# A change to a kernel

A Trainium2 kernel in Tile. Each change is traced through the code before it is run; then its result is given, and at the end why.

## The inputs

From the reference program:

~~~python
D_MODEL = 1024
BATCH = 1
SEQ = 2048
DEPTH = 1
DEC_BATCH = 8
DEC_SEQ = 16
PAST_LEN = 512
CHUNK = 64
SGU_CHUNK = 128
SB_BLOCK = 128
MIX_WIDTH = D_MODEL
SGU_WIDTH = MIX_WIDTH // 2
SGU_HEADS = 4
SGU_HEAD_DIM = SGU_WIDTH // SGU_HEADS
SB_WIDTH = MIX_WIDTH - SGU_WIDTH
SB_HEADS = 8
SB_HEAD_DIM = SB_WIDTH // SB_HEADS
D_FF = ((8 * D_MODEL // 3 + 127) // 128) * 128
CONV_WIDTH = 3
IN_WIDTH = 2 * SGU_WIDTH + 3 * SB_WIDTH
EPS = 1e-6
kernel_name = "hybrid_sgu_stickbreak_convffn_step"
_drawn_inputs = setup_inputs
def setup_inputs(seed: int = 0) -> dict:
    key = jax.random.key(seed)
    ks = jax.random.split(key, 24)
    n = lambda i, shape, s=1.0: jax.random.normal(ks[i], shape, jnp.float32) * s
    gain = lambda i, width: 1.0 + n(i, (DEPTH, width), 0.1)
    return {
        "x_prompt": n(0, (BATCH, SEQ, D_MODEL)),
        "x_sample": n(1, (DEC_BATCH, DEC_SEQ, D_MODEL)),
        "cache_sb_k": n(2, (DEPTH, DEC_BATCH, PAST_LEN, SB_HEADS, SB_HEAD_DIM)),
        "cache_sb_v": n(3, (DEPTH, DEC_BATCH, PAST_LEN, SB_HEADS, SB_HEAD_DIM)),
        "cache_ffn_conv": n(4, (DEPTH, DEC_BATCH, CONV_WIDTH - 1, 2 * D_FF)),
        "w_in": n(5, (DEPTH, D_MODEL, IN_WIDTH), D_MODEL ** -0.5),
        "g_pre_mix": gain(6, D_MODEL),
        "ln_v_g": gain(7, SGU_WIDTH),
        "ln_v_b": n(8, (DEPTH, SGU_WIDTH), 0.01),
        "w_spatial": n(9, (DEPTH, SGU_HEADS, SGU_CHUNK, SGU_CHUNK), SGU_CHUNK ** -0.5),
        "b_spatial": 1.0 + n(10, (DEPTH, SGU_HEADS, SGU_CHUNK), 0.1),
        "g_out_a": gain(11, SGU_WIDTH),
        "g_out_b": gain(12, SB_WIDTH),
        "w_out": n(13, (DEPTH, MIX_WIDTH, D_MODEL), MIX_WIDTH ** -0.5),
        "g_post_mix": gain(14, D_MODEL),
        "g_pre_ffn": gain(15, D_MODEL),
        "w_up": n(16, (DEPTH, D_MODEL, 2 * D_FF), D_MODEL ** -0.5),
        "conv_w": n(17, (DEPTH, CONV_WIDTH, 2 * D_FF), CONV_WIDTH ** -0.5),
        "conv_b": n(18, (DEPTH, 2 * D_FF), 0.01),
        "w_down": n(19, (DEPTH, D_FF, D_MODEL), D_FF ** -0.5),
        "g_post_ffn": gain(20, D_MODEL),
    }
def setup_inputs(seed=0):
    import zlib
    import numpy as np
    out = dict(_drawn_inputs(seed))
    spreads = {}
    factors = {'ln_v_b': 5.926, 'conv_b': 6.788}
    for name, (base, spread) in spreads.items():
        noise = np.random.default_rng([zlib.crc32(name.encode()), seed]).standard_normal(out[name].shape)
        drawn = base * np.exp(spread * noise) if base else spread * noise
        out[name] = __import__('jax').numpy.asarray(drawn.astype(out[name].dtype))
    for name, factor in factors.items():
        out[name] = (out[name] * factor).astype(out[name].dtype)
    return out
~~~

## The kernel

This version passes the check below. Parts that the changes do not touch are left out, as marked.

~~~python
from contextlib import ExitStack
import concourse.bass as bass
import concourse.tile as tile
from concourse import mybir
from concourse._compat import with_exitstack
F32 = mybir.dt.float32
F32R = mybir.dt.float32r
AF = mybir.ActivationFunctionType
ALU = mybir.AluOpType
PSUM = bass.MemoryType.PSUM
DRAM = bass.MemoryType.DRAM
P = 128
D = 1024
KD = D // P
SEQ = 2048
NSAMP = 128
NB, NS = 8, 16
TOK = SEQ + NSAMP
NTT = TOK // P
SGW = 512
HEADS, HD = 8, 64
PAST = 512
DFF = 2816
NF = DFF // P
# ... lines 25 to 31 stand in the diff
C_GPM, C_GOM, C_GPF, C_GOF = 0, 8, 16, 24
C_GA, C_GB = 32, 36
C_CW = 40
C_CB = C_CW + 3 * 2 * NF
C_N = C_CB + 2 * NF
@with_exitstack
def hybrid_kernel(ctx: ExitStack, tc: tile.TileContext, a: dict):
    nc = tc.nc
    dma = nc.sync.dma_start
    loaded = []
    def load(out, in_):
        with ExitStack() as c:
            if loaded:
                c.enter_context(tc.issue_after(loaded[-1]))
            loaded.append(dma(out, in_).ins)
    cpool = ctx.enter_context(tc.tile_pool(name="const", bufs=1, reuse_waits="tile"))
    dpool = ctx.enter_context(tc.tile_pool(name="dram", bufs=1, space=DRAM))
    ident = cpool.tile([P, P], F32, name="ident")
    ones = cpool.tile([P, P], F32, name="ones")
    mhalf = cpool.tile([P, 8], F32, name="mhalf")
    cvec = cpool.tile([P, C_N], F32, name="cvec")
# ... lines 53 to 56 left out
    nc.vector.tensor_copy(onesr, ones)
    masks = cpool.tile([P, NS], F32, name="masks")
    warm = cpool.tile([P, 1], F32, name="warm")
# ... lines 60 to 65 stand in the diff
            for i, (c0, c1) in enumerate(zip(cuts, cuts[1:])):
                sh = list(shape)
                sh[axis] = c1 - c0
                self.t.append(dpool.tile(sh, dt, name=f"{name}{i}").bitcast(F32))
        def parts(self, c0, c1):
            out = []
            for t, b0, b1 in zip(self.t, self.cuts, self.cuts[1:]):
                lo, hi = max(b0, c0), min(b1, c1)
                if lo < hi:
                    ix = [slice(None)] * self.axis + [slice(lo - b0, hi - b0)]
                    out.append((t[tuple(ix)], lo - c0, hi - c0))
            return out
    LATE = [0, PIECES[-1][0], TOK]
# ... lines 79 to 85 stand in the diff
    chains = []
    def tick():
        for g in list(chains):
            if next(g, StopIteration) is StopIteration:
                chains.remove(g)
    def finish():
        while chains:
            tick()
    def store(out, in_, then=None, wait=1):
        def chain():
            for _ in range(wait):
                yield
            stores.append(dma(out, in_).ins)
            if then is not None:
                stored.add(then)
        chains.append(chain())
    stored, stores = set(), []
    def drive(jobs, ready=(), more=()):
        more, nxt = list(more), []
# ... lines 105 to 116 left out
    def split(pool, src, shape, tag, bufs=None):
        hi = pool.tile(shape, F32R, tag=tag + "hi", name=tag + "hi", bufs=bufs)
        lo = pool.tile(shape, F32R, tag=tag + "lo", name=tag + "lo", bufs=bufs)
# ... lines 120 to 122 left out
    def weights(src, keep=None, out=None):
        wpool = wpools[-1]
        n = src.shape[1]
        wr = wpool.tile([P, KD, P], F32, tag="wr", name="wr", bufs=2)[:, :n]
# ... lines 127 to 129 left out
        hi, lo = out
# ... lines 131 to 143 left out
    def rstd_chain(pool, pspool, key, acc, n, width, shared=None, w=None):
# ... lines 145 to 148 left out
        out = pspool.tile([P, 512], F32, tag="st" + key, name="rb", bufs=1)
# ... lines 150 to 163 left out
        parts = 2 if w else 1
# ... lines 165 to 182 left out
        acc = pool.tile([P, 182], F32, tag="sqa" + key, name="sqa", bufs=1)
        for k0 in range(0, nk, 4):
# ... lines 185 to 187 left out
        return (yield from rstd_chain(pool, pspool, key, acc, n, width, w=182))[1]
    def sq_step(pool, key, acc, src, first, n, eng=None):
        if first:
            nc.scalar.activation(acc[:, :n], src, AF.Square)
        else:
            sq = pool.tile([P, TAIL if key == "y" else 384], F32, tag="sq1" + key, name="sq1", bufs=2)
            nc.scalar.activation(sq[:, :n], src, AF.Square)
            (eng or nc.gpsimd).tensor_tensor(out=acc[:, :n], in0=acc[:, :n], in1=sq[:, :n], op=ALU.add)
    held = set()
    def lock(key):
        while key in held:
            yield
        held.add(key)
    def mm3(ps, whi, wlo, ahi, alo, start, stop):
        nc.tensor.matmul(ps, lhsT=whi, rhs=ahi, start=start, stop=False)
        nc.tensor.matmul(ps, lhsT=whi, rhs=alo, start=False, stop=False)
        nc.tensor.matmul(ps, lhsT=wlo, rhs=ahi, start=False, stop=stop)
    kqs = ExitStack()
    kq, first = [], {}
    def open_kq():
        kq.append(kqs.enter_context(tc.tile_pool(name="p2k", bufs=1, reuse_waits="tile", side="right")))
    def load_keys(t, h, part):
        src, o0, o1 = k_s[h // 2].parts(NSAMP, TOK)[part]
        for hl in range(2):
            load(t.bitcast(F32)[hl * 64:hl * 64 + 64, o0:o1], src[hl, (h % 2) * 64:(h % 2 + 1) * 64])
# ... lines 213 to 221 stand in the diff
                    src[:, (h % 2) * 64:(h % 2 + 1) * 64].rearrange("j p n -> p j n"))
        return t
    with ExitStack() as c1:
        one = c1.enter_context(tc.tile_pool(name="p1c", bufs=1, reuse_waits="tile"))
        two = c1.enter_context(tc.tile_pool(name="p1b", bufs=2, reuse_waits="tile"))
        gat = c1.enter_context(tc.tile_pool(name="p1g", bufs=2, reuse_waits="tile"))
        prep = ExitStack()
        pre = prep.enter_context(tc.tile_pool(name="p1x", bufs=3, reuse_waits="tile", side="right"))
        wpools.append(c1.enter_context(tc.tile_pool(name="w1", bufs=2, reuse_waits="tile")))
        late = c1.enter_context(tc.tile_pool(name="p1l", bufs=2, reuse_waits="tile"))
        ps1 = c1.enter_context(tc.tile_pool(name="p1ps", bufs=6, space=PSUM, reuse_waits="tile"))
        ps1s = c1.enter_context(tc.tile_pool(name="p1st", bufs=1, space=PSUM, reuse_waits="tile"))
        def prep_chain(pc, H):
# ... lines 235 to 239 left out
            for k0 in range(0, KD, 4):
# ... lines 241 to 251 left out
                sq_sum(pre, "p", acc, x[:, :, :n], k0 == 0, n)
                yield
# ... lines 254 to 282 stand in the diff
                        yield
                    fn()
                if len(H) < 4:
                    chains.append(chain())
                else:
                    fn()
            def feature(fw, evac):
                def run(w):
                    whi, wlo = w
                    ps = ps1.tile([P, 512], F32, tag="ps", name="psf")[:, :n]
                    for k in range(KD):
                        mm3(ps, whi[:, k], wlo[:, k], H[0][:, k, :n], H[1][:, k, :n], k == 0, k == KD - 1)
                        if k == 3:
                            tick()
                    evac(ps)
                return (lambda: weights(a["win_f"][fw])), run
            def token(which, evac):
                pss = []
                def fetch(k):
                    wk = gat.tile([P, 512], F32, tag="wk", name="wk", bufs=3)
                    load(wk, a["win_t"][which, k])
                    return split(gat, wk, [P, 512], "wk", bufs=3)
                def run(k, w):
                    whi, wlo = w
                    if k == 0:
                        pss.extend(ps1.tile([P, 512], F32, tag="ps", name="pst") for _ in range(ntile))
                    for i in range(ntile):
                        hi, lo = H[0][:, k, i * P:(i + 1) * P], H[1][:, k, i * P:(i + 1) * P]
                        nc.tensor.matmul(pss[i], lhsT=hi, rhs=whi, start=(k == 0), stop=False)
                        nc.tensor.matmul(pss[i], lhsT=hi, rhs=wlo, start=False, stop=False)
                        nc.tensor.matmul(pss[i], lhsT=lo, rhs=whi, start=False, stop=(k == KD - 1))
                    if k == KD - 1:
# ... lines 315 to 330 stand in the diff
                    bst = two.tile([P, 6], F32, tag="bst", name="bst")
                    nc.vector.bn_stats(out=bst, in_=vt)
# ... lines 333 to 336 left out
                    rs = two.tile([P, 1], F32, tag="rs", name="rs")
                    nc.gpsimd.tensor_tensor(out=rs, in0=ve, in1=mhalf[:, 0:1], op=ALU.pow)
                    yield
                    nc.vector.tensor_scalar(out=vt, in0=vt, scalar1=bag[:, 0:1], scalar2=rs[:, 0:1],
                                            op0=ALU.subtract, op1=ALU.mult)
# ... lines 342 to 349 stand in the diff
                vt = gat.tile([P, 512], F32, tag="vt", name="vt")
# ... lines 351 to 388 stand in the diff
                thl = late.tile([P, 2, 384], F32R, tag="thl", name="thl", bufs=3)[:, :, :n]
                if isq:
# ... lines 391 to 397 left out
                store((q_s if isq else k_s)[f].parts(c0, c0 + n)[0][0].rearrange("h p n -> p h n"),
                      thl.bitcast(F32), (ft, pi))
                if c0 == 0:
# ... lines 401 to 412 stand in the diff
        for pi in range(len(PIECES)):
            Hn = [] if pi + 1 < len(PIECES) else None
            jobs += piece_jobs(pi, H, Hn)
            if Hn is not None:
                H = Hn
        def early():
            while len(H) < 4:
                yield
            prep.close()
            open_kq()
            for g in (1, 0):
                first["K", g] = key_tile(g)
# ... lines 425 to 432 stand in the diff
            yield
            yield
# ... lines 435 to 442 stand in the diff
            tick()
        dma(ident, a["ident"])
        chains.append(load_consts())
# ... lines 446 to 556 stand in the diff
                if ("K", g) not in shared:
# ... lines 558 to 626 stand in the diff
        s0, n0, n1 = FBLK[fb]
        subs = [(o, min(182, n0 + n1 - o)) for o in range(0, n0 + n1, 182)]
# ... lines 629 to 641 left out
        nxt = fetch_x1(*subs[0])
# ... lines 643 to 659 left out
    ypool = ctx.enter_context(tc.tile_pool(name="y", bufs=1, reuse_waits="tile", side="right"))
    h2 = []
    with ExitStack() as c3:
        ains = [c3.enter_context(tc.tile_pool(name=f"p3a{i}", bufs=1, reuse_waits="tile")) for i in range(2)]
        two = c3.enter_context(tc.tile_pool(name="p3b", bufs=2, reuse_waits="tile"))
        ps3 = c3.enter_context(tc.tile_pool(name="p3ps", bufs=5, space=PSUM, reuse_waits="tile"))
        ps3s = c3.enter_context(tc.tile_pool(name="p3st", bufs=1, space=PSUM, reuse_waits="tile"))
        def mix_prep_chain(pi, A):
# ... lines 668 to 672 left out
            ob = []
            for f0, f1, pool in ((0, 3, ains[0]), (3, 4, two)):
                t = pool.tile([P, f1 - f0, 384], F32, tag="obr", name="ob", bufs=1)
                ob += [t[:, f, :n] for f in range(f1 - f0)]
# ... lines 677 to 683 stand in the diff
                sq_step(two, "x", acc, ob[f], f == 0, n, nc.vector)
            yield
# ... lines 686 to 697 left out
            def fetch(k):
                t = two.tile([P, 2, 384], F32, tag="x", name="x", bufs=3)
                (load if k < 6 else dma)(t[:, :, :n], a["xT"][:, k:k + 2, c0:c0 + n])
                x.append(t)
# ... lines 702 to 749 left out
                    st["sum"] = two.tile([P, 384], F32, tag="sumx", name="sumx")
# ... lines 751 to 753 left out
                ps = ps3.tile([P, 512], F32, tag="ps", name="psm")
# ... lines 755 to 777 left out
        jobs = []
# ... lines 779 to 784 left out
    with ExitStack() as c4:
        two = c4.enter_context(tc.tile_pool(name="p4b", bufs=2, reuse_waits="tile"))
        one = c4.enter_context(tc.tile_pool(name="p4c", bufs=1, reuse_waits="tile"))
        psu = c4.enter_context(tc.tile_pool(name="p4u", bufs=2, space=PSUM, reuse_waits="tile"))
        psd = c4.enter_context(tc.tile_pool(name="p4d", bufs=2, space=PSUM, reuse_waits="tile"))
# ... lines 790 to 794 left out
        NT = 726
        def block_jobs(fb, h2, h2n):
# ... lines 797 to 804 left out
                ps = psu.tile([P, 1024], F32, tag="pu", name="pu")
# ... lines 806 to 845 left out
            def down(f0, G, m, parts, w):
                dhi, dlo = w
                if f0 == 0 and m == 0:
                    st["acc"] = one.tile([P, KD, NT], F32, tag="acc", name="acc")
                acc = st["acc"]
                last = f0 + G == NF
                CS = [slice(0, 362), slice(362, NT)]
                if last and h2n is None:
                    CS = [slice(0, TAIL), slice(TAIL, NT)]
# ... lines 855 to 871 left out
                            st["sum", pi] = one.tile([P, TAIL], F32, tag=f"sumy{pi}", name="sumy")
# ... lines 873 to 878 left out
                def fetch():
                    if pi == 0:
                        if m == 0:
                            st["keep"] = hpool.tile([P, KD, 728], F32R, tag="hlo", name="wl").rearrange(
                                "p k n -> p (k n)")
                        n = G * P
                        out = None
                        if (m + 1) * 2 * n <= KD * 728:
                            out = [st["keep"][:, (2 * m + i) * n:(2 * m + i + 1) * n].rearrange(
                                "p (i n) -> p i n", i=G) for i in range(2)]
                        st["w", m] = weights(a["wdown"][m][:, f0:f0 + G], out=out)
                    return st["w", m]
# ... lines 891 to 907 left out
            def y_chain(acc, c, pi, ssum):
# ... lines 909 to 915 left out
                for k in range(KD):
                    o = acc[:, k, c]
                    xr = two.tile([P, 364], F32, tag="xr", name="xr", bufs=4)
# ... lines 919 to 924 left out
                    for (lo, gc, ln) in parts:
                        (nc.gpsimd if k % 2 else nc.vector).tensor_tensor(
                            out=xr[:, lo:lo + ln], in0=xr[:, lo:lo + ln], in1=o[:, lo:lo + ln], op=ALU.add)
                        store(a["o_yT"][k, :, gc:gc + ln], xr[:, lo:lo + ln], wait=0)
# ... lines 929 to 963 left out
        jobs = []
# ... lines 965 to 972 left out
def _layout(inputs):
# ... lines 974 to 978 left out
    def tiles(w):
        k, m = w.shape
        return w.reshape(k // P, P, m // P, P).transpose(2, 1, 0, 3)
    o = {}
# ... lines 983 to 989 stand in the diff
    o["wdown"] = tiles(i["w_down"][0])
    o["cvec"] = np.concatenate(
        [cols(i[n][0]) for n in ("g_pre_mix", "g_post_mix", "g_pre_ffn", "g_post_ffn", "g_out_a", "g_out_b")]
# ... lines 993 to 999 stand in the diff
    o["hist"] = i["cache_ffn_conv"][0].transpose(2, 0, 1).reshape(2 * NF, P, NB, 2).transpose(1, 0, 2, 3)
    o["ident"] = np.eye(P, dtype=f32)
# ... lines 1002 to 1020 left out
    kk = r["o_kT"].T
    v = r["o_v"]
    c = np.ascontiguousarray
    cs = r["o_cs"].transpose(2, 3, 1, 0).reshape(1, NB, 2, 2 * DFF)
# ... lines 1025 to 1029 left out
~~~

## The check

Each version is built for the chip and then run in the instruction-level simulator with its race detector on. The run must end, and the outputs must be finite and agree with the reference within bounds. A version can fail by a data race, a semaphore race, a deadlock, NaN or inf, wrong values, a read of memory that it has not written, or a refusal by the build. The simulator fills memory that was never written with NaN and refuses most reads of bytes that still belong to an earlier tile. Tile gives a tile its slot at its first write; tiles of one tag take their slots in the order in which the code first writes them, while other ready work may be reordered; a deadlock over slots is found when the kernel is built. The race detector takes semaphore waits and drains, with what follows from them, as order. Queue order serves between TensorE's matmuls and transposes, except in the row-tile case below; on another engine it does not order a compute instruction's write after an earlier compute instruction's read, whatever the distance. It also counts as data races, when nothing orders them, two engines on one PSUM bank and 32-partition quadrant, reads included; two matmuls from different row tiles of one tiling mode into one bank and quadrant; and two Pool instructions in which different Q7 cores both read or both write the same 16 partitions, the cores being counted from each operand's start partition. A wait on an engine's compute instruction covers its earlier compute instructions. Most reads of SBUF or PSUM bytes last written under another tensor's name are refused, padding included.

## Change 1, to the kernel above

~~~diff
--- before.py
+++ after.py
@@ -25,7 +25,7 @@
 EPS = 1e-6
 PIECES = [(0, 384), (384, 384), (768, 384), (1152, 384), (1536, 384), (1920, 256)]
 FBLK = [(0, 362, 364), (722, 364, 364), (1448, 364, 364)]
-ORDER = [0, 8, 9, 1, 10, 2, 11, 3, 12, 4, 13, 5, 14, 6, 15, 7]
+PAIRS = [0, 4, 1, 5, 2, 6, 3, 7]
 FGROUPS = [5, 5, 4, 4, 4]
 NPART = 2
 TAIL = 470
@@ -60,6 +60,7 @@
     nc.scalar.activation(warm, mhalf[:, 0:1], AF.Gelu_apprx_tanh)
     qs = cpool.tile([P, 2, 4, NSAMP], F32R, name="qs")
     ks = cpool.tile([P, 2, 4, NSAMP], F32R, name="ks")
+    rall = cpool.tile([P, NTT], F32, name="rall")
     class Scratch:
         def __init__(self, name, shape, axis, cuts, dt=F32):
             self.axis, self.cuts, self.t = axis, cuts, []
@@ -79,7 +80,8 @@
     q_s = [Scratch(f"q_s{f}_", [2, P, TOK], 2, LATE, F32R) for f in range(4)]
     k_s = [Scratch(f"k_s{f}_", [2, P, TOK], 2, LATE, F32R) for f in range(4)]
     v_s = Scratch("v_s", [TOK, 512], 0, LATE)
-    na_s = dpool.tile([2, 4, P, TOK], F32R, name="na_s")
+    va_s = Scratch("va_s", [TOK, 512], 0, LATE)
+    na_s = Scratch("na_s", [2, 4, P, TOK], 3, [p[0] for p in PIECES] + [TOK], F32R)
     ob_s = Scratch("ob_s", [4, P, TOK], 2, [0, NSAMP] + [NSAMP + c * 512 for c in range(1, 5)])
     x1_s = Scratch("x1_s", [KD, P, TOK], 2, [0, 768, 1536, TOK])
     wpools = []
@@ -213,9 +215,9 @@
     def key_tile(h):
         slot = 2 if h == HEADS - 1 else h % 3
         return kq[slot // 2].tile([P, SEQ], F32R, tag=f"K{slot}", name="K2", bufs=1)
-    def load_queries(h, c):
-        t = kq[0].tile([P, 2, 512], F32R, tag="Q", name="Q", bufs=4)
-        for src, o0, o1 in q_s[h // 2].parts(NSAMP + c * 512, NSAMP + (c + 1) * 512):
+    def load_queries(h, pr):
+        t = kq[0].tile([P, 2, 256], F32R, tag="Q", name="Q", bufs=5)
+        for src, o0, o1 in q_s[h // 2].parts(NSAMP + pr * 256, NSAMP + (pr + 1) * 256):
             for hl in range(2):
                 rows = slice(hl * 64, hl * 64 + 64)
                 load(t.bitcast(F32)[rows, :, o0:o1],
@@ -254,29 +256,18 @@
             r, rp = yield from rstd_chain(late, ps1s, "p", acc, n, D, w=384)
             rb = late.tile([P, 384], F32, tag="rb", name="rb")
             nc.vector.tensor_copy(rb[:, :n], rp[:, :n])
+            nc.vector.tensor_copy(rall[:, c0 // P:(c0 + n) // P], r[:, :n // P])
             H += [r, rb]
         lng = one.tile([P, 2, 512], F32, name="lng")
-        bsp = one.tile([P, 2, 4, P], F32, name="bsp")
-        wst = one.tile([P, 2, 4, P], F32, name="wst")
         def load_consts():
             yield
             dma(lng, a["ln"])
-            dma(bsp, a["bsp"])
-            nc.gpsimd.memset(wst, 0.0)
-            dma(wst[:, 1], a["wst"])
-            for b in range(NB):
-                dma(wst[b * NS:(b + 1) * NS, 0, :, b * NS:(b + 1) * NS], a["wst"][0:NS, :, 0:NS])
-            for i in range(2):
-                nc.gpsimd.affine_select(out=wst[:, i], in_=wst[:, i], pattern=[[0, 4], [1, P]],
-                                        compare_op=ALU.is_ge, fill=0.0, base=0, channel_multiplier=-1)
             yield
             dma(masks, a["masks"])
         def piece_jobs(pi, H, Hn):
             c0, n = PIECES[pi]
             ntile = n // P
             jobs = []
-            us_ = []
-            va = []
             def when_ready(fn):
                 def chain():
                     while len(H) < 4:
@@ -315,16 +306,10 @@
                         for i in range(ntile):
                             evac(i, pss[i])
                 return [(lambda k=k: fetch(k), lambda w, k=k: run(k, w)) for k in range(KD)]
-            def evac_u(f, ps):
-                if f == 0:
-                    us_.append(gat.tile([P, 4, 384], F32, tag="u", name="u"))
-                u = us_[0]
-                nc.vector.tensor_tensor(out=u[:, f, :n], in0=ps, in1=H[3][:, :n], op=ALU.mult)
-                nc.scalar.activation(u[:, f, :n], u[:, f, :n], AF.Gelu_apprx_tanh)
             def evac_va(i, ps):
                 vt = gat.tile([P, 512], F32, tag="va", name="va", bufs=4)
                 nc.scalar.activation(vt, ps, AF.Gelu_apprx_tanh, scale=H[2][:, i:i + 1])
-                va.append(vt)
+                r0 = c0 + i * P
                 def chain():
                     for _ in range(i):
                         yield
@@ -342,8 +327,9 @@
                     nc.vector.tensor_tensor(out=vt, in0=vt, in1=lng[:, 0], op=ALU.mult)
                     yield
                     nc.vector.tensor_tensor(out=vt, in0=vt, in1=lng[:, 1], op=ALU.add)
-                    if c0 + i * P == 0:
+                    if r0 == 0:
                         dma(a["o_sgv"], vt)
+                    store(va_s.parts(r0, r0 + P)[0][0], vt)
                 chains.append(chain())
             def evac_v(i, ps):
                 r0 = c0 + i * P
@@ -351,38 +337,6 @@
                 nc.scalar.activation(vt, ps, AF.Copy, scale=H[2][:, i:i + 1])
                 store(a["o_v"][r0:r0 + P], vt)
                 store(v_s.parts(r0, r0 + P)[0][0], vt)
-                if i == ntile - 1:
-                    chains.append(gate_chain())
-            def gate_chain():
-                u = us_[0]
-                for i in range(ntile):
-                    ps = ps1.tile([P, 4, P], F32, tag="ps", name="psg")
-                    kind = 0 if c0 + i * P == 0 else 1
-                    for h in range(4):
-                        nc.tensor.matmul(ps[:, h], lhsT=va[i][:, h * P:(h + 1) * P], rhs=wst[:, kind, h],
-                                         start=True, stop=True)
-                    mx = two.tile([P, 4, P], F32, tag="mx", name="mx", bufs=1)
-                    nc.vector.tensor_tensor(out=mx, in0=ps, in1=bsp[:, kind], op=ALU.add)
-                    us = u[:, :, i * P:(i + 1) * P]
-                    nc.vector.tensor_tensor(out=us, in0=us, in1=mx, op=ALU.mult)
-                yield
-                acc = two.tile([P, 384], F32, tag="sumg", name="sumg", bufs=1)
-                for f in range(4):
-                    sq_step(two, "g", acc, u[:, f, :n], f == 0, n, nc.vector)
-                yield
-                yield
-                ra = (yield from rstd_chain(two, ps1s, "g", acc, n, SGW, w=384))[1]
-                for f in range(4):
-                    nhl = late.tile([P, 2, 384], F32R, tag="thl", name="nhl", bufs=3)[:, :, :n]
-                    nc.vector.scalar_tensor_tensor(out=u[:, f, :n], in0=u[:, f, :n],
-                                                   scalar=cvec[:, C_GA + f:C_GA + f + 1], in1=ra[:, :n],
-                                                   op0=ALU.mult, op1=ALU.mult)
-                    nc.scalar.copy(nhl[:, 0], u[:, f, :n])
-                    nc.vector.tensor_tensor(out=nhl[:, 1], in0=u[:, f, :n], in1=nhl[:, 0].bitcast(F32),
-                                            op=ALU.subtract)
-                    store(na_s.bitcast(F32)[:, f, :, c0:c0 + n].rearrange("h p n -> p h n"), nhl.bitcast(F32))
-                    if f == 1:
-                        yield
             def evac_qk(ft, ps):
                 isq, f = ft < 4, ft % 4
                 tf = late.tile([P, 384], F32, tag="tf", name="tf")
@@ -401,12 +355,10 @@
                     nc.vector.tensor_copy((qs if isq else ks)[:, :, f], thl[:, :, :NSAMP].bitcast(F32))
                 if ft == 4 and Hn is not None:
                     chains.append(prep_chain(PIECES[pi + 1], Hn))
-            for f in range(4):
-                jobs.append(feature(f, lambda ps, f=f: when_ready(lambda: evac_u(f, ps))))
-            jobs += token(1, evac_va)
-            jobs += token(0, evac_v)
+            jobs += token(1, lambda i, ps: when_ready(lambda: evac_va(i, ps)))
+            jobs += token(0, lambda i, ps: when_ready(lambda: evac_v(i, ps)))
             for ft in (4, 5, 6, 7, 0, 1, 2, 3):
-                jobs.append(feature(4 + ft, lambda ps, ft=ft: evac_qk(ft, ps)))
+                jobs.append(feature(ft, lambda ps, ft=ft: evac_qk(ft, ps)))
             return jobs
         jobs = []
         H = H0 = []
@@ -425,8 +377,8 @@
             for g in range(2):
                 load_keys(first["K", g], g, 0)
                 yield
-                for c in (2, 0):
-                    first["Q", g, c] = load_queries(g, c)
+                for pr in (PAIRS[1], PAIRS[0]):
+                    first["Q", g, pr] = load_queries(g, pr)
                     yield
             while (4, len(PIECES) - 1) not in stored:
                 yield
@@ -435,8 +387,8 @@
             for g in range(2):
                 load_keys(first["K", g], g, 1)
                 yield
-        head = jobs[-24]
-        jobs[-24] = (head[0], lambda w: (chains.append(early()), head[1](w)))
+        head = jobs[-20]
+        jobs[-20] = (head[0], lambda w: (chains.append(early()), head[1](w)))
         ready = [jobs[0][0]()]
         chains.append(prep_chain(PIECES[0], H0))
         for _ in range(4):
@@ -446,111 +398,127 @@
         drive(jobs, ready)
         finish()
     with ExitStack() as c2:
-        sam = c2.enter_context(tc.tile_pool(name="p2s", bufs=1, reuse_waits="tile"))
+        fil = c2.enter_context(tc.tile_pool(name="p2f", bufs=1, reuse_waits="tile"))
         c2.push(kqs)
         two = c2.enter_context(tc.tile_pool(name="p2b", bufs=2, reuse_waits="tile"))
         kq.append(two)
-        psz = c2.enter_context(tc.tile_pool(name="p2z", bufs=4, space=PSUM, reuse_waits="tile"))
-        pst = c2.enter_context(tc.tile_pool(name="p2t", bufs=3, space=PSUM, reuse_waits="tile"))
+        psz = c2.enter_context(tc.tile_pool(name="p2z", bufs=3, space=PSUM, reuse_waits="tile"))
+        pst = c2.enter_context(tc.tile_pool(name="p2t", bufs=2, space=PSUM, reuse_waits="tile"))
         pso = c2.enter_context(tc.tile_pool(name="p2o", bufs=1, space=PSUM, reuse_waits="tile"))
-        def weigh(W, step, fill, hide):
-            big = W > 1024
-            s = two.tile([P, 2048 if big else 1024], F32, tag="sB" if big else "sS", name="s", bufs=3)
-            S = two.tile([P, 2056 if big else 1032], F32, tag="SB" if big else "SS", name="S")
+        psf = c2.enter_context(tc.tile_pool(name="p2g", bufs=2, space=PSUM, reuse_waits="tile"))
+        def weigh(W, step, fill, hide, carry):
+            s = two.tile([P, 1024], F32, tag="s", name="s", bufs=4)
+            S = two.tile([P, 1032], F32, tag="S", name="S", bufs=3)
             for c0 in range(0, W, step):
                 cn = min(step, W - c0)
                 z = psz.tile([P, 512], F32, tag="z", name="z")[:, :cn]
                 fill(z, c0, cn)
                 nc.scalar.activation(s[:, c0:c0 + cn], z, AF.Sigmoid)
-                if c0 + cn == W:
+                if hide and c0 + cn == W:
                     hide(s)
                 nc.gpsimd.tensor_scalar(out=S[:, c0:c0 + cn], in0=s[:, c0:c0 + cn], scalar1=-1.0, scalar2=1.0,
                                         op0=ALU.mult, op1=ALU.add)
-            nc.gpsimd.memset(S[:, W:W + 1], 1.0)
+            if carry is None:
+                nc.gpsimd.memset(S[:, W:W + 1], 1.0)
+            else:
+                nc.gpsimd.tensor_copy(S[:, W:W + 1], carry)
             R = S[:, 0:W][:, ::-1]
-            nc.vector.tensor_tensor_scan(out=R, data0=R, data1=R, initial=1.0, op0=ALU.mult, op1=ALU.bypass)
+            nc.vector.tensor_tensor_scan(out=R, data0=R, data1=R, initial=1.0 if carry is None else carry,
+                                         op0=ALU.mult, op1=ALU.bypass)
             nc.vector.tensor_tensor(out=s[:, :W], in0=s[:, :W], in1=S[:, 1:W + 1], op=ALU.mult)
-            return s
-        def transposed(w, W, wT):
-            nb = (W + P - 1) // P
-            for j0 in range(0, nb, 4):
-                jn = min(4, nb - j0)
-                pt = pst.tile([P, 4, P], F32, tag="pt", name="pt")
-                full = 0
-                for j in range(jn):
-                    kn = min(P, W - (j0 + j) * P)
-                    nc.tensor.transpose(pt[:kn, j], w[:, (j0 + j) * P:(j0 + j) * P + kn], ident)
-                    if kn == P:
-                        full += 1
-                    else:
-                        nc.scalar.copy(wT[:kn, j0 + j], pt[:kn, j])
-                if full:
-                    nc.scalar.copy(wT[:, j0:j0 + full], pt[:, :full])
+            return s, S
         loaded.append(stores[-1])
         units = []
-        obs = sam.tile([P, 4, NSAMP], F32, name="obs")
-        sam.tile([P, 176], F32, name="pad")
+        obs = fil.tile([P, 4, NSAMP], F32, name="obs")
         def sample_unit(b):
             W = PAST + NS
+            H = W // 2
             st = {}
             def pre():
-                qb = sam.tile([P, 2, 640], F32R, tag="qb", name="qb")
-                nc.gpsimd.memset(qb.bitcast(F32), 0.0)
+                qb = [fil.tile([P, KD * P], F32R, tag=t, name="qb", bufs=2)[:, :640] for t in ("xh", "xl")]
                 for hl in range(2):
+                    nc.gpsimd.memset(qb[hl].bitcast(F32), 0.0)
                     for g in range(2):
                         rows = slice(g * 64, g * 64 + 64)
                         nc.vector.tensor_copy(
-                            qb[rows, hl].rearrange("p (k c) -> p k c", c=160)[:, :, g * NS:(g + 1) * NS],
+                            qb[hl][rows].rearrange("p (k c) -> p k c", c=160)[:, :, g * NS:(g + 1) * NS],
                             qs[rows, hl, :, b * NS:(b + 1) * NS].bitcast(F32))
-                vnew = sam.tile([NS, 512], F32, tag="vnew", name="vnew")
+                vnew = fil.tile([P, 512], F32, tag="va", name="vnew", bufs=2)[:NS]
                 load(vnew, v_s.parts(b * NS, (b + 1) * NS)[0][0])
-                khi = sam.tile([P, 4, W], F32R, tag="ckhi", name="ckhi")
-                klo = sam.tile([P, 4, W], F32R, tag="cklo", name="cklo")
-                kr = sam.tile([P, 4, 512], F32, tag="vc", name="kr")[:, :, :PAST]
-                load(kr, a["ckT"][b])
-                tc.keep_in_program_order(nc.scalar.copy(khi[:, :, :PAST], kr))
-                tc.keep_in_program_order(nc.vector.tensor_tensor(
-                    out=klo[:, :, :PAST], in0=kr, in1=khi[:, :, :PAST].bitcast(F32), op=ALU.subtract))
-                for hl, kk in enumerate((khi, klo)):
-                    nc.vector.tensor_copy(kk[:, :, PAST:], ks[:, hl, :, b * NS:(b + 1) * NS].bitcast(F32))
-                vc = sam.tile([P, 4, 512], F32, tag="vc", name="vc")
+                vc = fil.tile([P, 4, 512], F32, tag="ub", name="vc", bufs=2)
+                k = []
+                for c in range(2):
+                    k0, k1 = c * H, min((c + 1) * H, PAST)
+                    n = k1 - k0
+                    kr = fil.tile([P, 4 * H], F32, tag="xr", name="kr").rearrange("p (k n) -> p k n", k=4)[:, :, :n]
+                    load(kr, a["ckT"][b][:, :, k0:k1])
+                    hi, lo = (fil.tile([P, 4 * H], F32R, tag=f"fw{2 * c + i}", name=f"ck{i}").rearrange(
+                        "p (k n) -> p k n", k=4) for i in range(2))
+                    tc.keep_in_program_order(nc.scalar.copy(hi[:, :, :n], kr))
+                    tc.keep_in_program_order(nc.vector.tensor_tensor(
+                        out=lo[:, :, :n], in0=kr, in1=hi[:, :, :n].bitcast(F32), op=ALU.subtract))
+                    if n < H:
+                        for hl, kk in enumerate((hi, lo)):
+                            nc.vector.tensor_copy(kk[:, :, n:], ks[:, hl, :, b * NS:(b + 1) * NS].bitcast(F32))
+                    k.append((hi, lo))
                 load(vc, a["cv"][b])
-                st["k"], st["v"] = (qb, khi, klo), (vc, vnew)
+                st["k"], st["v"] = (qb, k), (vc, vnew)
             def weights_():
-                qb, khi, klo = st["k"]
+                qb, k = st["k"]
                 def fill(z, c0, cn):
+                    hi, lo = k[c0 // H]
                     for kt in range(4):
-                        q0, q1 = qb[:, 0, kt * P:(kt + 1) * P], qb[:, 1, kt * P:(kt + 1) * P]
-                        mm3(z, q0, q1, khi[:, kt, c0:c0 + cn], klo[:, kt, c0:c0 + cn], kt == 0, kt == 3)
+                        q0, q1 = (q[:, kt * P:(kt + 1) * P] for q in qb)
+                        mm3(z, q0, q1, hi[:, kt], lo[:, kt], kt == 0, kt == 3)
                 def hide(s):
                     nc.gpsimd.tensor_tensor(out=s[:, PAST:W], in0=s[:, PAST:W], in1=masks, op=ALU.mult)
-                st["w"] = weigh(W, W // 2, fill, hide)
+                st["w"] = weigh(W, H, fill, hide, None)[0]
             def transposes():
-                st["wT"] = sam.tile([P, 5, P], F32, tag="wTs", name="wT")
-                transposed(st["w"], W, st["wT"])
+                w = st["w"]
+                wT = st["wT"] = fil.tile([P, 8 * P], F32, tag="nhl", name="wTs").rearrange("p (j c) -> p j c", c=P)
+                pt = pst.tile([P, 4, P], F32, tag="pt", name="pt")
+                for j in range(4):
+                    nc.tensor.transpose(pt[:, j], w[:, j * P:(j + 1) * P], ident)
+                nc.scalar.copy(wT[:, :4], pt)
+                pt = pst.tile([P, 4, P], F32, tag="pt", name="pt")
+                nc.tensor.transpose(pt[:NS, 0], w[:, PAST:W], ident)
+                nc.scalar.copy(wT[:NS, 4], pt[:NS, 0])
             def values(part):
                 if part:
                     return
                 vc, vnew = st["v"]
-                po = pso.tile([P, 4, 64], F32, tag="po", name="po")
-                for kt in range(4):
-                    cs = slice(kt * P, (kt + 1) * P)
-                    for j in range(5):
-                        kn = P if j < 4 else NS
-                        nc.tensor.matmul(po[:, kt], lhsT=vc[:, j, cs] if j < 4 else vnew[:, cs],
-                                         rhs=st["wT"][:kn, j, (kt // 2) * 64:(kt // 2) * 64 + 64],
-                                         start=(j == 0), stop=(j == 4))
-                for kt in range(4):
-                    for g in range(2):
-                        o = (kt % 2) * 32 + g * NS
-                        nc.vector.tensor_copy(obs[g * 64:g * 64 + 64, kt, b * NS:(b + 1) * NS],
-                                              po[g * 64:g * 64 + 64, kt, o:o + NS])
+                wT = st["wT"]
+                po = pso.tile([P, 256], F32, tag="po", name="pos")[:, :P]
+                for j in range(5):
+                    kn = P if j < 4 else NS
+                    for kt in range(4):
+                        cs = slice(kt * P, (kt + 1) * P)
+                        nc.tensor.matmul(po[kt * 32:(kt + 1) * 32], lhsT=wT[:kn, j, kt * 32:(kt + 1) * 32],
+                                         rhs=vc[:, j, cs] if j < 4 else vnew[:, cs], start=(j == 0), stop=(j == 4))
+                o = fil.tile([P, 512], F32, tag="o", name="os", bufs=2)[:, :P]
+                nc.scalar.copy(o, po)
+                pt = pst.tile([P, 4, P], F32, tag="pt", name="pt")
+                nc.tensor.transpose(pt[:, 0], o, ident)
+                for g in range(2):
+                    rows = slice(g * 64, g * 64 + 64)
+                    nc.vector.tensor_copy(obs[rows, :, b * NS:(b + 1) * NS], pt[rows, 0].rearrange(
+                        "p (k c) -> p k c", c=32)[:, :, g * NS:(g + 1) * NS])
                 if b == NB - 1:
                     dma(ob_s.parts(0, NSAMP)[0][0].rearrange("f p n -> p f n"), obs)
             return pre, weights_, transposes, values
-        def prompt_unit(hp, t, g, shared):
-            W = P * (t + 1)
-            h, c = 2 * hp + g, t // 4
+        def sections(pr):
+            n = 2 * pr + 2
+            if n <= 8:
+                return [(0, n)]
+            left = 4 if n <= 12 else 8
+            return [(left, n), (0, left)]
+        def prompt_unit(hp, pr, sec, i, g, shared):
+            t = 2 * pr + i
+            b0, b1 = sections(pr)[sec]
+            n = min(b1, t + 1) - b0
+            own = b0 + n == t + 1
+            W = P * n
+            h, c = 2 * hp + g, pr // 2
             cs = slice(NSAMP + c * 512, NSAMP + (c + 1) * 512)
             st = {}
             def pre():
@@ -558,69 +526,187 @@
                     shared["K", g] = key_tile(h)
                     for part in range(2):
                         load_keys(shared["K", g], h, part)
-                if ("Q", g, c) not in shared:
-                    shared["Q", g, c] = load_queries(h, c)
+                if ("Q", g, pr) not in shared:
+                    shared["Q", g, pr] = load_queries(h, pr)
             def weights_():
-                if g == 0 and t == ORDER[2]:
+                if "V" not in shared and pr == PAIRS[1]:
                     shared["V"] = two.tile([P, 16, P], F32, tag="V", name="V", bufs=1)
                     for src, o0, o1 in v_s.parts(NSAMP, TOK):
                         load(shared["V"][:, o0 // P:o1 // P],
                              src[:, hp * P:(hp + 1) * P].rearrange("(j p) c -> p j c", p=P))
-                K2, Q = shared["K", g], shared["Q", g, c]
-                tq = (t % 4) * P
+                K2, Q = shared["K", g], shared["Q", g, pr]
                 def fill(z, c0, cn):
                     for j in range(2):
-                        nc.tensor.matmul(z, lhsT=Q[:, j, tq:tq + P], rhs=K2[:, c0:c0 + cn],
+                        nc.tensor.matmul(z, lhsT=Q[:, j, i * P:(i + 1) * P], rhs=K2[:, b0 * P + c0:b0 * P + c0 + cn],
                                          start=(j == 0), stop=(j == 1))
                 def hide(s):
                     nc.gpsimd.affine_select(out=s[:, W - P:W], in_=s[:, W - P:W], pattern=[[-1, P]],
                                             compare_op=ALU.is_gt, fill=0.0, base=0, channel_multiplier=1)
-                st["w"] = weigh(W, 512, fill, hide)
+                st["w"], S = weigh(W, 512, fill, hide if own else None, None if own else shared["left", t, g])
+                if b0:
+                    shared["left", t, g] = two.tile([P, 1], F32, tag="left", name="left", bufs=8)
+                    nc.vector.tensor_copy(shared["left", t, g], S[:, 0:1])
             def transposes():
-                if t % 2 == 0:
-                    big = t >= 8
-                    shared["T", t, g] = two.tile([P, 16 if big else 8, 2 * P], F32, tag="wTB" if big else "wTS",
-                                                 name="wT")
-                transposed(st["w"], W, shared["T", t - t % 2, g][:, :, (t % 2) * P:(t % 2 + 1) * P])
+                for j0 in range(b0, b0 + n, 4):
+                    jn = min(4, b0 + n - j0)
+                    if ("T", pr, j0, g) not in shared:
+                        shared["T", pr, j0, g] = two.tile([P, 4, 2 * P], F32, tag="wT", name="wT", bufs=6)
+                    pt = pst.tile([P, 4, P], F32, tag="pt", name="pt")
+                    for j in range(jn):
+                        nc.tensor.transpose(pt[:, j], st["w"][:, (j0 - b0 + j) * P:(j0 - b0 + j + 1) * P], ident)
+                    nc.scalar.copy(shared["T", pr, j0, g][:, :jn, i * P:(i + 1) * P], pt[:, :jn])
             def values(part):
-                if g == 0 or t % 2 == 0:
+                if g == 0 or i == 0:
                     return
-                cut = [(t + 1) * i // NPART for i in range(NPART + 1)]
-                if part == 0:
-                    st["po"] = pso.tile([P, 2 * P], F32, tag="po", name="po")
-                po = st["po"]
+                cut = [b0 + n * p // NPART for p in range(NPART + 1)]
+                if part == 0 and own:
+                    shared["po", pr] = pso.tile([P, 2 * P], F32, tag="po", name="po")
+                po = shared["po", pr]
                 for j in range(cut[part], cut[part + 1]):
                     q = slice(P if j == t else 0, 2 * P)
+                    last = j == (b1 - 1 if b0 == 0 else -1)
+                    first_ = own and j == b0
                     for gg in range(2):
+                        T = shared["T", pr, b0 + (j - b0) // 4 * 4, gg]
                         nc.tensor.matmul(po[gg * 64:gg * 64 + 64, q], lhsT=shared["V"][:, j, gg * 64:(gg + 1) * 64],
-                                         rhs=shared["T", t - 1, gg][:, j, q], start=(j == 0), stop=(j == t))
-                if part < NPART - 1:
+                                         rhs=T[:, (j - b0) % 4, q], start=first_, stop=last)
+                if part < NPART - 1 or b0:
                     return
                 if ("ob", c) not in shared:
                     shared["ob", c] = two.tile([P, 512], F32, tag="ob", name="ob")
                     shared["n", c] = 0
                 ob = shared["ob", c]
-                nc.vector.tensor_copy(ob[:, (t % 4 - 1) * P:(t % 4 + 1) * P], po)
+                nc.vector.tensor_copy(ob[:, (pr % 2) * 256:(pr % 2 + 1) * 256], po)
                 shared["n", c] += 1
                 if shared["n", c] == 2:
                     dma(ob_s.parts(cs.start, cs.stop)[0][0][hp], ob)
-            return pre, weights_, transposes, values
-        SAMPLES = [(hp, i) for hp in range(3) for i in (7, 11, 15)][:NB]
+            return pre, weights_, transposes, values, W
+        wst = fil.tile([P, 2, 4, P], F32, name="wst")
+        bst = fil.tile([P, 2, 4], F32, name="bst")
+        ga = fil.tile([P, 512], F32, name="ga")
+        def load_gating():
+            dma(bst, a["bst"])
+            dma(ga, a["ga"])
+            nc.gpsimd.memset(wst, 0.0)
+            dma(wst[:, 1], a["wst"])
+            for b in range(NB):
+                dma(wst[b * NS:(b + 1) * NS, 0, :, b * NS:(b + 1) * NS], a["wst"][0:NS, :, 0:NS])
+            for i in range(2):
+                nc.gpsimd.affine_select(out=wst[:, i], in_=wst[:, i], pattern=[[0, 4], [1, P]],
+                                        compare_op=ALU.is_ge, fill=0.0, base=0, channel_multiplier=-1)
+        def gate_chain(i, u):
+            kind = 0 if i == 0 else 1
+            vt = fil.tile([P, 512], F32, tag="va", name="va", bufs=2)
+            load(vt, va_s.parts(i * P, (i + 1) * P)[0][0])
+            yield
+            pm = psf.tile([P, 4, P], F32, tag="pf", name="pm")
+            for h in range(4):
+                nc.tensor.matmul(pm[:, h], lhsT=wst[:, kind, h], rhs=vt[:, h * P:(h + 1) * P], start=True, stop=True)
+            o = fil.tile([P, 512], F32, tag="o", name="o", bufs=2)
+            for h in range(4):
+                hs = slice(h * P, (h + 1) * P)
+                nc.vector.scalar_tensor_tensor(out=o[:, hs], in0=pm[:, h], scalar=bst[:, kind, h:h + 1],
+                                               in1=u[:, hs], op0=ALU.add, op1=ALU.mult)
+            six = two.tile([P, 6], F32, tag="six", name="six")
+            nc.vector.bn_stats(out=six, in_=o)
+            mv = two.tile([P, 2], F32, tag="mv", name="mv")
+            nc.vector.bn_aggr(out=mv, in_=six)
+            ms = two.tile([P, 1], F32, tag="ms", name="ms")
+            nc.vector.scalar_tensor_tensor(out=ms, in0=mv[:, 0:1], scalar=mv[:, 0:1], in1=mv[:, 1:2],
+                                           op0=ALU.mult, op1=ALU.add)
+            nc.vector.tensor_scalar(out=ms, in0=ms, scalar1=EPS, scalar2=None, op0=ALU.add)
+            rs = two.tile([P, 1], F32, tag="rs", name="rs")
+            nc.gpsimd.tensor_tensor(out=rs, in0=ms, in1=mhalf[:, 0:1], op=ALU.pow)
+            yield
+            nc.vector.scalar_tensor_tensor(out=o, in0=o, scalar=rs, in1=ga, op0=ALU.mult, op1=ALU.mult)
+            yield
+            pt = psf.tile([P, 4, P], F32, tag="pf", name="pn")
+            for h in range(4):
+                nc.tensor.transpose(pt[:, h], o[:, h * P:(h + 1) * P], ident)
+            nhl = fil.tile([P, 2, 4, P], F32R, tag="nhl", name="nhl")
+            nc.scalar.copy(nhl[:, 0], pt)
+            nc.vector.tensor_tensor(out=nhl[:, 1], in0=pt, in1=nhl[:, 0].bitcast(F32), op=ALU.subtract)
+            dst = na_s.parts(i * P, (i + 1) * P)[0][0]
+            for hl in range(2):
+                store(dst[hl].rearrange("f p n -> p f n"), nhl[:, hl].bitcast(F32))
+        def gating():
+            load_gating()
+            uw = []
+            for k in range(KD):
+                wr = fil.tile([P, 1056], F32, tag="xr", name="ur")[:, :512]
+                load(wr, a["win_u"][k])
+                w = fil.tile([P, 2, 528], F32R, tag=f"fw{k}", name="uw")[:, :, :512]
+                g = cvec[:, C_GPM + k:C_GPM + k + 1]
+                nc.scalar.activation(w[:, 0], wr, AF.Copy, scale=g)
+                nc.vector.scalar_tensor_tensor(out=w[:, 1], in0=wr, scalar=g, in1=w[:, 0].bitcast(F32),
+                                               op0=ALU.mult, op1=ALU.subtract)
+                uw.append(w)
+                yield
+            def fetch(i):
+                xr = fil.tile([P, 1056], F32, tag="xr", name="xr")[:, :KD * P].rearrange("p (k n) -> p k n", n=P)
+                load(xr, a["xT"][:, :, i * P:(i + 1) * P])
+                hi, lo = (fil.tile([P, KD * P], F32R, tag=t, name=t, bufs=2).rearrange("p (k n) -> p k n", n=P)
+                          for t in ("xh", "xl"))
+                nc.scalar.copy(hi, xr)
+                nc.vector.tensor_tensor(out=lo, in0=xr, in1=hi.bitcast(F32), op=ALU.subtract)
+                return hi, lo
+            x = fetch(0)
+            n = 0
+            for i in range(NTT):
+                if n == 0:
+                    n = m = 4 if i < 8 else 3
+                    ub = fil.tile([P, 4, 512], F32, tag="ub", name="ub", bufs=2)
+                nxt = fetch(i + 1) if i + 1 < NTT else None
+                ps = psf.tile([P, 512], F32, tag="pf", name="pu")
+                for k in range(KD):
+                    hi, lo, w = x[0][:, k], x[1][:, k], uw[k]
+                    nc.tensor.matmul(ps, lhsT=hi, rhs=w[:, 0], start=(k == 0), stop=False)
+                    nc.tensor.matmul(ps, lhsT=hi, rhs=w[:, 1], start=False, stop=False)
+                    nc.tensor.matmul(ps, lhsT=lo, rhs=w[:, 0], start=False, stop=(k == KD - 1))
+                    if k % 2:
+                        yield
+                nc.scalar.activation(ub[:, m - n], ps, AF.Copy, scale=rall[:, i:i + 1])
+                n -= 1
+                if n == 0:
+                    nc.scalar.activation(ub[:, :m], ub[:, :m], AF.Gelu_apprx_tanh)
+                    def rest(i=i, m=m, ub=ub):
+                        for j in range(m):
+                            yield from gate_chain(i - m + 1 + j, ub[:, j])
+                    chains.append(rest())
+                x = nxt
+        NSTEP = KD + NTT * 4
+        SAMPLES = [4 + 5 * b for b in range(NB)]
+        work = []
         for hp in range(4):
             shared = first if hp == 0 else {}
-            for i, t in enumerate(ORDER):
-                if (hp, i) in SAMPLES:
-                    units.append(sample_unit(SAMPLES.index((hp, i))))
-                for g in range(2):
-                    units.append(prompt_unit(hp, t, g, shared))
-        PRE, LAG = 4, 3
+            for pr in PAIRS:
+                for sec in range(len(sections(pr))):
+                    for i in range(2):
+                        for g in range(2):
+                            units.append(prompt_unit(hp, pr, sec, i, g, shared))
+        for b in reversed(range(NB)):
+            units.insert(SAMPLES[b] - b, sample_unit(b) + (0,))
+        PRE, LAG = 6, 3
         stages = [(0, -PRE, ()), (1, 0, ())]
         stages += [(3, LAG + 1 + part, (part,)) for part in reversed(range(NPART))]
         stages += [(2, LAG, ())]
+        begin = max(SAMPLES) + LAG + 1 + NPART + 1
+        total = sum(u[4] for u in units[begin:-6])
+        fill_, done, steps = gating(), 0, 0
         for i in range(-PRE, len(units) + LAG + 1 + NPART):
             for stage, lag, args in stages:
                 if 0 <= i - lag < len(units):
                     units[i - lag][stage](*args)
+            if begin <= i < len(units):
+                done += units[i][4]
+                while steps * total < NSTEP * done and fill_:
+                    if next(fill_, StopIteration) is StopIteration:
+                        fill_ = None
+                    steps += 1
+                    tick()
+        while fill_ and next(fill_, StopIteration) is not StopIteration:
+            tick()
+        finish()
     wpools.append(ctx.enter_context(tc.tile_pool(name="w3", bufs=2, reuse_waits="tile", side="right")))
     hpool = ctx.enter_context(tc.tile_pool(name="h2", bufs=1, reuse_waits="tile", side="right"))
     def ffn_prep_chain(pool, pspool, fb, out, free):
@@ -677,7 +763,7 @@
                 for src, o0, o1 in ob_s.parts(c0, c0 + n):
                     dma(t[:, :, o0:o1], src[f0:f1].rearrange("f p n -> p f n"))
             for hl, t in enumerate((ahi, alo)):
-                dma(t.bitcast(F32)[:, 0:4, :n], na_s.bitcast(F32)[hl, :, :, c0:c0 + n].rearrange("f p n -> p f n"))
+                dma(t.bitcast(F32)[:, 0:4, :n], na_s.parts(c0, c0 + n)[0][0][hl].rearrange("f p n -> p f n"))
             yield
             acc = two.tile([P, 384], F32, tag="suma", name="suma", bufs=1)
             for f in range(4):
@@ -983,7 +1069,8 @@
     x = np.concatenate([i["x_sample"].reshape(NSAMP, D), i["x_prompt"].reshape(SEQ, D)], 0)
     o["xT"] = x.T.reshape(KD, P, TOK).transpose(1, 0, 2)
     w = i["w_in"][0]
-    o["win_f"] = tiles(np.concatenate([w[:, 0:512], w[:, 1024:2048]], 1))
+    o["win_f"] = tiles(w[:, 1024:2048])
+    o["win_u"] = w[:, 0:512].reshape(KD, P, 512)
     o["win_t"] = np.stack([w[:, 2048:2560], w[:, 512:1024]]).reshape(2, KD, P, 512)
     o["wout"] = tiles(i["w_out"][0])
     o["wup"] = tiles(i["w_up"][0])
@@ -993,7 +1080,8 @@
         + [cols(i["conv_w"][0].reshape(-1)), cols(i["conv_b"][0])], 1)
     o["ln"] = np.broadcast_to(np.stack([i["ln_v_g"][0], i["ln_v_b"][0]]), (P, 2, 512))
     bs = i["b_spatial"][0]
-    o["bsp"] = np.broadcast_to(np.stack([np.tile(bs[:, :NS], (1, NB)), bs]), (P, 2, 4, P))
+    o["bst"] = np.stack([np.tile(bs[:, :NS], (1, NB)), bs]).transpose(2, 0, 1)
+    o["ga"] = np.broadcast_to(i["g_out_a"][0], (P, 512))
     o["wst"] = i["w_spatial"][0].transpose(2, 0, 1)
     o["ckT"] = i["cache_sb_k"][0].transpose(0, 2, 3, 1).reshape(NB, 4, P, PAST).transpose(0, 2, 1, 3)
     o["cv"] = i["cache_sb_v"][0].reshape(NB, 4, P, 512).transpose(0, 2, 1, 3)
~~~

### Trace

1. The diff in order.
   - `ORDER` becomes `PAIRS`; a `rall` constant column tile is added.
   - `va_s` is added, and `na_s` is now cut at `PIECES`.
   - Queries become [P,2,256] tiles, tag `Q`, bufs 5.
   - Phase 1 loses the u features, `bsp`, `wst` and `gate_chain`. `evac_va` stores to `va_s`. The job offset becomes -20.
   - In phase 2, pool `fil` replaces `sam`. PSUM is `psz` 3, `pst` 2, `pso` 1, `psf` 2. `weigh` takes a `carry` and returns `s, S`.
   - `sample_unit` moves to shared `fil` tags, writes one `po` in four 32-partition strips and transposes it back through `pt`.
   - `prompt_unit` covers a pair of query tiles and, for long rows, two sections that share one `po`. `SAMPLES` and PRE get new values, and the gating generator is new.
   - Phase 3 reads `na_s.parts`. The layout gains `win_u`, `bst` and `ga`.

2. Phase 1. A piece now has 8+8+8 = 24 jobs, so `jobs[-20]` is job 4 of the last piece, a `token(1)` step. Each token set takes `ntile` = 3 of the 6 `ps` slots. Is `rall` written before it is read? `rall[:, c0 // P:(c0 + n) // P]` covers columns 0-2, 3-5, ..., 15-16, all 17 over six pieces. Its reader is `scale=rall[:, i:i + 1]` in phase 2. Covered.

3. PSUM total in phase 2. `z` 3 + `pt` 2 + `po` 1 + `pf` 2 = 8 banks, exactly the eight that the Trainium skill gives per partition. It fits, and `po` has one slot.

4. Scan over sections. Pair 4 has n = 10, so `sections` gives [(4,10),(0,4)]. The right section scans from column W-1 down with `S[:, W:W+1]` = 1.0. `left` takes `S[:, 0:1]`, the product over that section, and the left section starts with `initial=carry` and `S[:, W]` = carry. `left` has four live tiles per pair against bufs 8. The arithmetic agrees with an unsplit scan.

5. Sample values. `qb` column kt·160+g·16 is column kt·32+g·16 of block kt, so w row kt·32+g·16+q belongs to head 2kt+g. `po[kt * 32:(kt + 1) * 32]` holds those rows against 128 value columns. After the transpose, rows g·64.. and columns k·32+g·16.. are copied to `obs`. The four groups interleave over j in one bank, but each owns its own quadrant; the Trainium skill's PSUM page says `first_mm` clears only the quadrants written, so they are independent. Every `lhsT` and `rhs` starts at row 0. The indexing holds.

6. Where do samples fall in the unit list? `SAMPLES` = 4, 9, 14, ..., 39, inserted at `SAMPLES[b] - b` = 4, 8, 12, ..., 32 of the prompt list. Prompt indices:
   - pair 0: 0-3 (one section)
   - pair 4: 4-7 for (4,10), 8-11 for (0,4)
   - pair 1: 12-15
   - pair 5: 16-19 and 20-23
   - pair 2: 24-27
   - pair 6: 28-31 and 32-35

   Sample 1 enters at prompt index 8, between the two sections of pair 4. In final numbering, pair 4's right section is 5-8, sample 1 is 9 and the left section is 10-13. Samples 4 (index 20, inside pair 5) and 7 (index 32, inside pair 6) repeat the pattern.

7. How long does pair 4's `po` live? Unit 8 is i=1, g=1, so t = 9 and n = min(10,10)-4 = 6, and `own` is true. `shared["po", pr] = pso.tile(...)` runs in its `values(0)`. At part 1, `if part < NPART - 1 or b0: return` leaves without evacuating, since b0 = 4. Unit 13 (b0 = 0) takes the same tile through `po = shared["po", pr]`, adds blocks 0-3 and only then runs `nc.vector.tensor_copy(ob[...], po)`. The only slot stays occupied until that copy.

8. What does the schedule emit between? `values(0)` has lag 4, `values(1)` lag 5 and transposes lag 3, emitted in the order part 1, part 0, transposes.
   - i = 12: unit 8 `values(0)`, first write of pair 4's `po`.
   - i = 13: unit 8 `values(1)`; then sample 1 `values(0)`, which writes a new tile of tag "po", copies it to `o` and transposes `o` into a new `pt`; then unit 10's transposes.
   - i = 14, 15, 16: transposes of units 11, 12, 13.
   - i = 17, 18: unit 13 `values(0)` and `values(1)`, then the evacuation.

   Sample 1's `po` has no slot until i = 18's work is done.

9. Can the scheduler run unit 13's work first? Other ready work may overtake a blocked write, so suppose the sample's `po` matmuls are set aside. Unit 13's values read `T = shared["T", pr, b0 + (j - b0) // 4 * 4, gg]` for j0 = 0, filled by transposes of units 10-13, each through `pst.tile(..., tag="pt")`. Those `pt` tiles are first written in code after sample 1's `pt` of `nc.tensor.transpose(pt[:, 0], o, ident)`, and tiles of one tag get their first write in code order. Sample 1's `pt` needs `nc.scalar.copy(o, po)`, hence the sample's `po`, hence pair 4's slot. The circle is sample `po` → pair 4's evacuation → unit 13's values → `T` → later `pt` → sample `pt` → sample `po`. The second `pt` buffer does not help, because the block is on order rather than count. No schedule breaks it.

10. A second place: `fw0`-`fw3` have one buffer, and with PRE = 6 and samples 5 apart, sample b+1's `pre` is emitted before sample b's `weights_`. At i = 8, `pre` of unit 14 asks for `fw2` through a copy under `tc.keep_in_program_order`, ahead of unit 8's sigmoids. Unit 8 (W = 768) uses 2 `z` slots and sample 9 needs 2 more of only 3, so its second `z` awaits a unit 8 sigmoid. If the kept copy holds later ScalarE work, this is also a circle. That call's exact meaning is not printed, so this stays only possible.

11. Gating. It begins at i = 46, after sample 39's last values at i = 43 (part 1 returns at once), so `xr`, `fw`, `ub` and `va` are asked for in a consistent order. In `gate_chain`, GpSimd reads only SBUF (`ms`, `mhalf`), and the PSUM reads of `pm` and `pt` are on VectorE and ScalarE. Phase 3's `parts(c0, c0 + n)[0][0]` meets one whole cut, `na_s` being cut at `PIECES`. The SBUF total cannot be formed from the printed lines.

12. Weighing. The `po`/`pt` circle at sample 1 is certain on every schedule and is met at the build, before any run could show a race or a wrong value. The `fw` circle, if real, has the same outcome. The forecast is a deadlock over slots.

Verdict before the run: it deadlocks (chance of passing: 4 in 100).

### Result

The version deadlocked.

~~~text
DeadlockException: Deadlock detected!
Tile pos_4520 (needed by I-4521, InstMatmult from kernel.py::496) is waiting for a slot of tag 'po' of pool 'p2o' (bufs=1); all of that tag's slots are held by po_4461.
Tile vnew_4486 (needed by I-4487, InstDMACopy from kernel.py::46) is waiting for a slot of tag 'va' of pool 'p2f' (bufs=2); all of that tag's slots are held by vnew_4121, vnew_4280.
Tile s_4557 (needed by I-4572, InstActivation from kernel.py::416) is waiting for a slot of tag 's' (without tag= or offset=, a tile's tag is its name) of pool 'p2b' (bufs=4); all of that tag's slots are held by s_4411, s_4431, s_4451, s_4504.
Tile z_4622 (needed by I-4623, InstMatmult from kernel.py::540) is waiting for a slot of tag 'z' (without tag= or offset=, a tile's tag is its name) of pool 'p2z' (bufs=3); all of that tag's slots are held by z_4559, z_4574, z_4605.
Tile qb_4861 (needed by I-4863, InstMemset from kernel.py::440) is waiting for a slot of tag 'xh' of pool 'p2f' (bufs=2); all of that tag's slots are held by qb_4478, qb_4662.
Tile qb_4862 (needed by I-4866, InstMemset from kernel.py::440) is waiting for a slot of tag 'xl' of pool 'p2f' (bufs=2); all of that tag's slots are held by qb_4479, qb_4663.
If the tiles on a line above must be live at the same time, raise bufs= for their tag or give some of them another tag.
  line 1105, in kernel: with tile.TileContext(nc, schedule_with_timeline_sim=True) as tc:
~~~

## Trying a fix

Steps 6 to 9 found it: `po_4461` is the tile of pair 4, `pos_4520` that of sample 1, and tag 'po' has bufs=1. The `SAMPLES` line set it off. Samples 4 and 7 repeat the slip, so every sample needs a place between pairs.

~~~diff
--- before.py
+++ after.py
@@ -676,5 +676,5 @@
                 x = nxt
         NSTEP = KD + NTT * 4
-        SAMPLES = [4 + 5 * b for b in range(NB)]
+        SAMPLES = [4 + 13 * b for b in range(NB)]
         work = []
         for hp in range(4):
~~~

Samples now enter at prompt indices 4 + 12b, that is 4, 16, 28 and 40 of each 48, always just before pair 4, 5, 6 or 7 begins. The preceding pair's evacuation is emitted before the sample's `po`. With samples 13 apart, `pre` follows the previous sample's last values, so the single `fw` buffers suffice too. Gating begins at 102 instead of 46 and is packed more densely; a fault there or in phase 3 may have been hidden. Chance of passing: 70 in 100.

The patched version passed the check.

The run confirms that the fault is gone and shows no second one; the patched version was not run on a chip. The patch cures the fault by placement, not by extra order. It gives up the overlap of gating with units 46 to 101. "every sample needs a place between pairs" is too strict: only a place after a right section's last unit and before the left section's last unit asks for `po` while it is open. "of each 48" is too wide: the eight samples fall in the first two of the four runs of 48 prompt units.

## Why change 1 failed

The check states the deciding rule: one tag's tiles are first written in the order of the code, so later `pt` tiles cannot overtake the sample's. Before the change each prompt unit that opened `po` also copied it out in its own last `values` part. No sample's values could then be emitted while the slot waited on a later unit's transposes. The two sections took that protection away.

On a chip. The build stops while the instructions are being ordered, so no program exists and nothing reaches a chip.

The trace in hindsight. The forecast was right, and by the real cause. Steps 6 to 9 decided it.

Step 1 is false where it says that `prompt_unit` covers a pair of query tiles: one unit takes one tile, `t = 2 * pr + i`, of one head in one section, and four units make up a section of a pair.

Step 2 is false in one number: "Each token set takes `ntile` = 3"; the last piece is 256 wide, so it takes 2.

Step 10 rested on a guess about `tc.keep_in_program_order`, as it admitted. The failing run answers it for the place named: the four slots of tag 's' were held by the tiles of units 10 to 13 (`s_4411`, `s_4431`, `s_4451`, `s_4504`), so unit 8's `s` had been released and its sigmoids had been scheduled. That circle therefore did not close at i = 8. The patched version does not test the point again, since its samples are 13 apart.

Step 11's reading that `parts(c0, c0 + n)[0][0]` meets one cut rests on left-out lines that set `c0, n`.

To carry over. When a change keeps an accumulator open across several scheduled units, check whether work emitted between its first write and its copy-out asks for the same tag with no slot free, and whether the closing work waits on that work, for example through another tag's first-write order. The two together deadlock; work that only waits for the slot does not.
